# A change to a kernel

A Trainium2 kernel in raw Bass. Each change is traced through the code before it is run; then its result is given, and at the end why.

## The inputs

From the reference program:

~~~python
D_MODEL = 1024
BATCH = 1
SEQ = 256
DEPTH = 2
N_EVEN = (DEPTH + 1) // 2
N_ODD = DEPTH // 2
MEM_LEN = 256
NORM_EPS = 1e-6
MLA_HEADS = 8
MLA_NOPE = 64
MLA_ROPE = 32
MLA_QK = MLA_NOPE + MLA_ROPE
MLA_V = 64
MLA_Q_RANK = 384
MLA_KV_RANK = 256
ROPE_BASE = 10000.0
Q_BLOCK = 128
RW_HEADS = 8
RW_HEAD = 64
RW_DIM = RW_HEADS * RW_HEAD
RW_DECAY_LORA = 64
RW_AAA_LORA = 64
RW_GATE_LORA = 128
RW_LN_EPS = 64e-5
MLA_IN = MLA_Q_RANK + MLA_KV_RANK + MLA_ROPE
RW_IN = 3 * RW_DIM + RW_DECAY_LORA + RW_AAA_LORA + RW_GATE_LORA
EVEN_IN = MLA_IN + RW_IN
EVEN_MIX = MLA_HEADS * MLA_V + RW_DIM
SSM_INNER = 2 * D_MODEL
SSM_HEAD = 64
SSM_HEADS = SSM_INNER // SSM_HEAD
SSM_GROUPS = 4
SSM_STATE = 128
SSM_CONV = 4
SSM_CHUNK = 256
SSM_CONV_DIM = SSM_INNER + 2 * SSM_GROUPS * SSM_STATE
ODD_IN = SSM_INNER + SSM_CONV_DIM + SSM_HEADS
X_HEADS = 4
X_HEAD = 128
X_DIM = X_HEADS * X_HEAD
FFN_HIDDEN = -((-8 * D_MODEL) // (3 * 256)) * 256
EPS = 1e-6
CONV_WIDTH = 4
LRU_BLOCKS = 8
def setup_inputs(seed=0):
    out = dict(first_inputs(seed))
    for name, value in second_inputs(seed + 1).items():
        if name != "x":
            out[name + "_2"] = value
    return out
def setup_inputs(seed=0):
    import zlib
    import numpy as np
    out = dict(_drawn_inputs(seed))
    spreads = {}
    factors = {'mla_q_norm': 3.19,
     'mla_q_hnorm': 3.383,
     'mla_k_hnorm': 4.449,
     'xa_norm_x': 3.919,
     'xa_norm_mem': 2.769,
     'xa_q_hnorm': 3.499,
     'xa_k_hnorm': 3.944,
     'ln_mix_2': 2.69,
     'ln_ffn_2': 2.677,
     'e_lru_b_a_2': 8.0,
     'e_lru_b_i_2': 4.09,
     'e_q_norm_2': 8.0,
     'e_k_norm_2': 8.0,
     'e_sinks_2': 24.368,
     'o_out_norm_2': 21.594}
    for name, (base, spread) in spreads.items():
        noise = np.random.default_rng([zlib.crc32(name.encode()), seed]).standard_normal(out[name].shape)
        drawn = base * np.exp(spread * noise) if base else spread * noise
        out[name] = jnp.asarray(drawn.astype(out[name].dtype))
    for name, factor in factors.items():
        out[name] = (out[name] * factor).astype(out[name].dtype)
    return out
~~~

## The kernel

This version passes the check below. Parts that the changes do not touch are left out, as marked.

~~~python
from contextlib import ExitStack
import numpy as np
import concourse.bass as bass
from concourse import mybir
F32 = mybir.dt.float32
F32R = mybir.dt.float32r
I32 = mybir.dt.int32
U32 = mybir.dt.uint32
ALU = mybir.AluOpType
ACT = mybir.ActivationFunctionType
AX = mybir.AxisListType.X
P = 128
T = 256
TT = T // P
D = 1024
KD = D // P
EPS = 1e-6
NEG = -1e30
LEVELS = [2, 4, 8, 16, 32, 64]
BANKS = 8
BANK = 512
SLOTS = 4
SLOT = 4096
# ... lines 24 to 28 left out
def shape_constants():
# ... lines 30 to 33 left out
    parts = {}
# ... lines 35 to 56 left out
    at, where = 0, {}
# ... lines 58 to 69 left out
ROW_PARAMS = [
# ... lines 71 to 75 left out
    at, where = 0, {}
    for name, layer, n in table:
# ... lines 78 to 83 left out
def laid_out_params(inputs):
    cols = [np.asarray(inputs[name][layer]).reshape(-1, P).T for name, layer, _ in COLUMN_PARAMS]
    cols.append(np.asarray(inputs["o_router_2"][0]).reshape(KD, P, 8).transpose(1, 0, 2).reshape(P, KD * 8))
    rows = [np.asarray(inputs[name][layer]).reshape(1, -1) for name, layer, _ in ROW_PARAMS]
# ... lines 88 to 90 left out
        self.new_semaphore, self.engine, self.sem, self.count = new_semaphore, engine, None, 0
    def enter(self, stage):
        self.sem, self.count = self.new_semaphore(f"{stage}_{self.engine}_done"), 0
    def tick(self):
        self.count += 1
        return self.sem, 1
    def at(self):
        return self.sem, self.count
class Bank:
    def __init__(self, ap):
        self.ap, self.free = ap, None
class Slot:
    def __init__(self, ap, low, sem):
        self.ap, self.low, self.sem, self.loads, self.free, self.lent = ap, low, sem, 0, None, False
def build(nc, a, out, stages=None):
    with ExitStack() as ctx:
        def new_semaphore(name):
# ... lines 108 to 113 left out
        xT_sb = sb("xT", KD * T)
        memT_sb = sb("memT", KD * T)
        ring_base = nc.sbuf_base
        ring = sb("ring", SLOTS * SLOT)
        ring_low = nc.alloc_sbuf_tensor_at("ring_low", [P, SLOTS * SLOT], F32R, offset=ring_base)
        SMALL = -(-(COLUMNS + ROWS + TT) // 8) * 8
        small = sb("small_tensors", SMALL)
        params_landed = new_semaphore("params_landed"), 3 * 16
        def column_param(name, layer=0):
            at, n = COLUMN_AT[name, layer]
            return small[:, at:at + n]
        def row_param(name, layer=0):
            at, n = ROW_AT[name, layer]
# ... lines 127 to 130 left out
        psum = ctx.enter_context(nc.psum_tensor("banks", [P, BANKS * BANK], F32))
        h = h_sb[:].rearrange("p (t d) -> p t d", t=TT)
        xT = xT_sb[:].rearrange("p (k t) -> p k t", t=T)
# ... lines 134 to 141 left out
        memT = memT_sb[:].rearrange("p (k t) -> p k t", t=T)
# ... lines 143 to 145 left out
        ident = const("ident")
        banks = [Bank(psum[:, b * BANK:(b + 1) * BANK]) for b in range(BANKS)]
        turn = [0]
        def take_bank():
            turn[0] += 1
            return banks[(turn[0] - 1) % BANKS]
        part_turn = {}
        def take_bank_of(n, first):
            part_turn[first] = part_turn.get(first, -1) + 1
# ... lines 155 to 160 stand in the diff
            top[0] += cols
            assert top[0] <= ARENA, top[0]
            return ap if dt == F32 else ap.bitcast(dt)
        def split_room(name, cols):
# ... lines 165 to 167 left out
            assert top[0] <= ARENA, top[0]
# ... lines 169 to 174 left out
        def room3(n, m):
            return room(n * m).rearrange("p (n m) -> p n m", m=m)
        V, S, M, G = (Lane(new_semaphore, n) for n in ("vector", "scalar", "tensor", "gpsimd"))
        block = ctx.enter_context(nc.Block())
        waited = {}
        def unseen(eng, *marks):
            for m in marks:
                if isinstance(m, list):
                    yield from unseen(eng, *m)
                elif m is not None and m[1] > waited.get((eng.engine, m[0].name), 0):
# ... lines 185 to 191 left out
            def _(dve):
                for due in unseen(dve, before):
                    dve.wait_ge(*due)
            @block.scalar
            def _(act):
                for due in unseen(act, before):
                    act.wait_ge(*due)
            @block.tensor
            def _(pe):
                for due in unseen(pe, before):
                    pe.wait_ge(*due)
            @block.gpsimd
            def _(pool):
                for due in unseen(pool, before):
                    pool.wait_ge(*due)
            top[0] = keep
        class Params:
            def __init__(self, stage, by_sync=False):
                self.sem, self.loads, self.by_sync = new_semaphore(f"{stage}_params_landed"), 0, by_sync
            def load(self, dst, src):
                self.loads += 1
                if self.by_sync:
                    @block.sync
                    def _(sp):
                        sp.dma_start(dst, src, allow_slow_non_contiguous=True).then_inc(self.sem, 16)
                    return dst
                @block.gpsimd
                def _(pool):
                    pool.dma_start(dst, src, allow_slow_non_contiguous=True).then_inc(self.sem, 16)
                return dst
            def rows(self, src, n):
# ... lines 223 to 225 left out
        def take_slot():
# ... lines 227 to 230 left out
        def load_weights(src, shape3):
            slot = take_slot()
# ... lines 233 to 236 left out
            def _(sp):
                for due in unseen(sp, slot.free):
                    sp.wait_ge(*due)
                sp.dma_start(view, src.rearrange("(k p) n -> p k n", p=shape3[0])).then_inc(slot.sem, 16)
            slot.loads += 1
            return slot, view, low, (slot.sem, 16 * slot.loads)
        def transpose_tiles(src, n_k, ready, dst, gain=None, gain_ready=None):
            marks = []
            for k0 in range(0, n_k, 2):
# ... lines 246 to 256 left out
                turned = M.at()
                if gain is None:
                    @block.scalar
                    def _(act):
                        act.wait_ge(*turned)
                        act.copy(dst[:, k0:k0 + len(ks), :],
                                 bank.ap[:, 0:len(ks) * T].rearrange("p (k t) -> p k t", t=T)).then_inc(*S.tick())
                    bank.free = S.at()
                else:
                    @block.vector
                    def _(dve):
                        for due in unseen(dve, gain_ready):
                            dve.wait_ge(*due)
                        dve.wait_ge(*turned)
# ... lines 271 to 275 left out
        def transpose_split(src, n_k, ready, high, low, gain, gain_ready):
            for k0 in range(0, n_k, 2):
# ... lines 278 to 288 left out
                turned = M.at()
                part = lambda k: bank.ap[:, (k - k0) * T:(k - k0 + 1) * T]
                @block.scalar
                def _(act):
                    for due in unseen(act, gain_ready):
                        act.wait_ge(*due)
                    act.wait_ge(*turned)
# ... lines 296 to 317 left out
            def _(pool):
                for due in unseen(pool, ready):
                    pool.wait_ge(*due)
                pool.tensor_tensor(x, x, const("minus_half")[:, 0:n], ALU.pow).then_inc(*G.tick())
            return G.at()
        def row_rstd(src, n, ready, eps=EPS):
# ... lines 324 to 335 left out
            def _(dve):
                dve.wait_ge(*summed)
                dve.tensor_scalar(rstd, rstd, 1.0 / n, eps, ALU.mult, ALU.add).then_inc(*V.tick())
            return rstd, reciprocal_root(rstd, TT, V.at())
        def norm_rows(src, n, ready, eps=EPS):
            rstd, have = row_rstd(src, n, ready, eps)
            scaled = room3(TT, n)
# ... lines 343 to 349 left out
        def norm_turned(src, n, ready, dst, gain, gain_ready):
            scaled, have = norm_rows(src, n, ready)
# ... lines 352 to 354 left out
        def project(lhs, n_k, w, n_cols, ready, take, first_col=0, rows=P, loaded=None):
            chunk = 512 if n_k <= 8 else 256
            for c0 in range(0, n_cols, chunk):
                n = min(chunk, n_cols - c0)
                if loaded is None:
                    slot, view, _, landed = load_weights(w[:, first_col + c0:first_col + c0 + n], (rows, n_k, n))
                else:
                    slot, view, _, landed = loaded
# ... lines 363 to 376 left out
        def split_piece(view, low_view, shape, landed, after=None):
# ... lines 378 to 382 left out
            def _(act):
                for due in unseen(act, landed, piece_free[at], after):
                    act.wait_ge(*due)
                act.copy(high, view).then_inc(*S.tick())
# ... lines 387 to 390 left out
                    def _(dve):
                        dve.wait_ge(*rounded)
                        dve.tensor_tensor(low_view, view, high.bitcast(F32), ALU.subtract).then_inc(*V.tick())
                    return V.at()
                @block.gpsimd
                def _(pool):
                    pool.wait_ge(*rounded)
                    pool.tensor_tensor(low_view, view, high.bitcast(F32), ALU.subtract).then_inc(*G.tick())
# ... lines 399 to 405 left out
        def project_parts(lhs, n_k, w, n_cols, ready, take, first_col=0, after=None, during={}):
            rows = P
# ... lines 408 to 414 left out
            def split_one(i):
                c0, n, k0, k1 = pieces[i]
# ... lines 417 to 422 left out
            for i, (c0, n, k0, k1) in enumerate(pieces):
# ... lines 424 to 426 left out
                slot, _, low, _ = slot_of_chunk[c0]
# ... lines 428 to 444 left out
        def project_few(w, first_col, n, ready, dst):
            slot, view, low, landed = load_weights(w[:, first_col:first_col + n], (P, KD, n))
# ... lines 447 to 460 left out
            def _(act):
                act.wait_ge(*have)
                act.copy(turned_sb[0:n, :], bank.ap[0:n, 0:T]).then_inc(*S.tick())
# ... lines 464 to 475 left out
            def _(dve):
                dve.wait_ge(*have)
                dve.tensor_copy(dst, bank2.ap[:, 0:TT * n].rearrange("p (t n) -> p t n", t=TT)).then_inc(*V.tick())
# ... lines 479 to 481 left out
        def copy_out(dst):
            def take(ps, mark, t, c0, n):
# ... lines 484 to 486 left out
                    def _(act):
                        act.wait_ge(*mark)
                        act.copy(dst[:, t, c0:c0 + n], ps).then_inc(*S.tick())
                    return S.at()
                @block.vector
                def _(dve):
                    dve.wait_ge(*mark)
                    dve.tensor_copy(dst[:, t, c0:c0 + n], ps).then_inc(*V.tick())
# ... lines 495 to 498 left out
            def _(dve):
                dve.wait_ge(*mark)
                dve.tensor_tensor(h[:, t, c0:c0 + n], h[:, t, c0:c0 + n], ps, ALU.add).then_inc(*V.tick())
            return V.at()
        def both():
            return [V.at(), S.at()]
# ... lines 505 to 516 left out
        def head_norm(x, n_heads, width, ready, gain, scratch):
# ... lines 518 to 540 left out
        def attention(q, k, v, heads, d, dv, scale, y, ready, mask=None, causal=False, sink=None):
# ... lines 542 to 545 left out
            def turn_qk(i):
# ... lines 547 to 557 left out
                turned = M.at()
                @block.scalar
                def _(act):
                    for due in unseen(act, turned, qk_used.get(i - 2)):
                        act.wait_ge(*due)
                    act.copy(qk[0:d, :], bank.ap[0:d, :]).then_inc(*S.tick())
                bank.free = S.at()
                copied[i] = S.at()
            def scores(i):
# ... lines 567 to 580 left out
                def _(dve):
# ... lines 582 to 586 left out
                    else:
                        dve.tensor_scalar(b["s"], bank.ap, scale, None, ALU.mult).then_inc(*V.tick())
# ... lines 589 to 607 left out
            def turn_weights(i):
# ... lines 609 to 629 left out
                turned = M.at()
                p_used[i] = M.at()
                @block.scalar
                def _(act):
                    for due in unseen(act, turned, pt_used.get(i - 2)):
                        act.wait_ge(*due)
                    act.copy(b["pt"], bank.ap).then_inc(*S.tick())
# ... lines 637 to 668 left out
        def invert(groups):
            r4 = lambda ap: ap.rearrange("p (g n) -> p g n", g=4)
            wide = lambda ap: ap.unsqueeze(1).to_broadcast([P, 4, P])
            for g in groups:
                @block.vector
                def _(dve):
# ... lines 675 to 679 left out
                    dve.tensor_tensor(r4(g["X"]), r4(g["X"]), wide(ident), ALU.add).then_inc(*V.tick())
                    dve.tensor_tensor(r4(g["XT"]), r4(g["XT"]), wide(ident), ALU.add).then_inc(*V.tick())
                g["N"].free = V.at()
                g["have"] = V.at()
            for n, s in enumerate(LEVELS):
                for g in groups:
# ... lines 686 to 702 left out
                    @block.scalar
                    def _(act):
                        for due in unseen(act, g.get("y_used")):
                            act.wait_ge(*due)
# ... lines 707 to 720 stand in the diff
                                pe.matmul(bz.ap[:, c], g["XT"][:, c], g["Y"][:, c], start=True, stop=True)
                            last = pe.matmul(bzt.ap[:, c], g["Y"][:, c], g["XT"][:, c], start=True, stop=True)
                        last.then_inc(*M.tick())
                    have = M.at()
                    g["y_used"] = M.at()
                    @block.vector
                    def _(dve):
                        dve.wait_ge(*have)
                        if not final:
                            dve.tensor_tensor(g["X"], g["X"], bz.ap, ALU.add).then_inc(*V.tick())
                        dve.tensor_tensor(g["XT"], g["XT"], bzt.ap, ALU.add).then_inc(*V.tick())
                    if not final:
                        bz.free = V.at()
                    bzt.free = V.at()
                    g["have"] = V.at()
        def mla_and_rwkv():
            QR, KVR, RO, NO, HD = 384, 256, 32, 64, 96
            H = 8
            RW = 512
            MI = QR + KVR + RO
            IN = MI + 3 * RW + 256
            g_in, g_q, g_kv = (column_param(n) for n in ("ev_norm", "mla_q_norm", "mla_kv_norm"))
# ... lines 743 to 745 left out
            proj = room3(TT, IN)
            y = room3(TT, D)
            keep = top[0]
            normed = norm_turned(h, D, None, x_parts, g_in, params_landed)
            project_parts(x_parts, KD, a["ev_w_in"][0], IN, normed, copy_out(proj))
            have = both()
            uq = load_weights(a["mla_w_uq"][0], (P, 3, H * HD))
            ukv = load_weights(a["mla_w_ukv"][0], (P, 2, H * 128))
            @block.vector
            def _(dve):
                dve.wait_ge(rest_sem, 16)
            @block.scalar
            def _(act):
                act.wait_ge(rest_sem, 16)
            @block.tensor
            def _(pe):
                pe.wait_ge(rest_sem, 16)
            @block.gpsimd
# ... lines 764 to 770 stand in the diff
            q = room3(TT, H * HD)
            kv = room3(TT, H * 128)
            k = room3(TT, H * HD)
            ang = room3(TT, 16)
# ... lines 775 to 778 left out
            def _(dve):
                dve.wait_ge(*params_landed)
# ... lines 781 to 805 left out
            def _(act):
                act.wait_ge(*reduced)
                for x in tables:
                    act.activation(x, x, ACT.Sin).then_inc(*S.tick())
# ... lines 810 to 827 stand in the diff
            @block.gpsimd
            def _(pool):
                for due in unseen(pool, kv_have):
                    pool.wait_ge(*due)
                for t in range(TT):
                    pool.tensor_copy(kh[t][:, :, 0:NO], kvh[t][:, :, 0:NO]).then_inc(*G.tick())
                    pool.tensor_copy(kh[t][:, :, NO:HD], proj[:, t, QR + KVR:MI].unsqueeze(1).to_broadcast([P, H, RO])
                                     ).then_inc(*G.tick())
            k_have = G.at()
            done_k = head_norm(flat(k), TT * H, HD, k_have, gh_k, scratch)
# ... lines 838 to 844 left out
            attention(lambda t, i: qh[t][:, i, :], lambda t, i: kh[t][:, i, :], lambda t, i: kvh[t][:, i, NO:128],
                      H, HD, 64, HD ** -0.5, lambda i: y[:, :, i * 64:(i + 1) * 64], rotated,
                      mask=const("causal"), causal=True)
            rwkv(proj[:, :, MI:IN], y[:, :, RW:2 * RW], keep, loaded)
# ... lines 849 to 864 stand in the diff
            names = ("rw_w0", "rw_a0", "rw_k_k", "rw_k_a", "rw_ln_g", "rw_ln_b")
# ... lines 866 to 874 stand in the diff
            shift_sem = new_semaphore("rwkv_shift_landed")
            EVEN = 113
            @block.vector
            def _(dve):
                for due in unseen(dve, slot.free):
                    dve.wait_ge(*due)
                dve.memset(prev[0:1, 0, :], 0.0).then_inc(*V.tick())
            zeroed = V.at()
            @block.sync
            def _(sp):
                for due in unseen(sp, have, slot.free):
                    sp.wait_ge(*due)
                sp.dma_start(prev[1:EVEN, :, :], p[0:EVEN - 1, :, :]).then_inc(shift_sem, 16)
# ... lines 888 to 894 stand in the diff
                        dve.wait_ge(*due)
                    dve.wait_ge(*par.landed())
                    dve.wait_ge(*zeroed)
                    dve.tensor_tensor(prev, prev, p, ALU.subtract).then_inc(*V.tick())
                    dve.wait_ge(*V.at())
# ... lines 900 to 907 stand in the diff
            enter("rwkv", keep)
            par, rows, r_k, w2a2, g2, dead_rows = loaded
            shifted = None
            decay, lr, gate, kk = (room3(TT, RW) for _ in range(4))
            base = top[0]
            r, k, v = (p[:, :, i * RW:(i + 1) * RW] for i in range(3))
            lora = p[:, :, 3 * RW:]
            @block.scalar
            def _(act):
                for due in unseen(act, shifted):
# ... lines 918 to 923 left out
            for j, w in enumerate(widths):
                bank = take_bank()
                @block.tensor
                def _(pe):
# ... lines 928 to 930 left out
                    for t in range(TT):
                        last = pe.transpose(bank.ap[0:w, t * P:(t + 1) * P], lora[:, t, j * 64:j * 64 + w], ident)
                    last.then_inc(*M.tick())
                turned = M.at()
                @block.vector
                def _(dve):
                    for due in unseen(dve, shifted):
                        dve.wait_ge(*due)
                    dve.wait_ge(*turned)
                    dve.tensor_copy(lT[0:w, j, :], bank.ap[0:w, 0:T]).then_inc(*V.tick())
                bank.free = V.at()
            turned = V.at()
            for j, (w, dst, bias) in enumerate(((64, decay, rows["rw_w0"]), (64, lr, rows["rw_a0"]), (128, gate, None))):
                wt = w2a2[j] if j < 2 else g2
                for t in range(TT):
                    bank = take_bank()
                    @block.tensor
                    def _(pe):
                        for due in unseen(pe, bank.free):
                            pe.wait_ge(*due)
                        pe.wait_ge(*turned)
                        pe.wait_ge(*par.landed())
# ... lines 953 to 964 left out
            def _(act):
                act.wait_ge(*have)
                act.activation(decay, decay, ACT.Sigmoid).then_inc(*S.tick())
                act.activation(lr, lr, ACT.Sigmoid).then_inc(*S.tick())
            sig = S.at()
            scratch = room3(TT, RW)
# ... lines 971 to 974 left out
            def _(dve):
                dve.wait_ge(*sig)
                dve.tensor_scalar(decay, decay, -float(np.exp(-0.5)), None, ALU.mult).then_inc(*V.tick())
                dve.tensor_tensor(kk, k, both_tiles(rows["rw_k_k"]), ALU.mult).then_inc(*V.tick())
                dve.wait_ge(*V.at())
                dve.tensor_tensor(scratch, kk, kk, ALU.mult).then_inc(*V.tick())
                dve.wait_ge(*V.at())
                dve.tensor_reduce(norm, by_head(scratch), AX, ALU.add).then_inc(*V.tick())
                dve.wait_ge(*V.at())
                dve.tensor_scalar(norm, norm, 1e-24, None, ALU.max).then_inc(*V.tick())
                dve.tensor_scalar(scratch, lr, 1.0, None, ALU.subtract).then_inc(*V.tick())
                dve.wait_ge(*V.at())
                dve.tensor_tensor(scratch, scratch, both_tiles(rows["rw_k_a"]), ALU.mult).then_inc(*V.tick())
                dve.wait_ge(*V.at())
                dve.scalar_tensor_tensor(out=k, in0=scratch, scalar=1.0, in1=k, op0=ALU.add, op1=ALU.mult).then_inc(*V.tick())
# ... lines 990 to 992 left out
            def _(dve):
                dve.wait_ge(*root)
                dve.tensor_tensor(by_head(kk), by_head(kk), norm.unsqueeze(2).to_broadcast([P, TT * H, N]),
                                  ALU.mult).then_inc(*V.tick())
            have_kk = V.at()
            up, down = room3(TT, RW), room3(TT, RW)
            for t in range(TT):
                bank = take_bank()
                @block.tensor
                def _(pe):
                    for due in unseen(pe, bank.free, log_decay):
                        pe.wait_ge(*due)
                    pe.matmul(bank.ap, const("upto_mid"), decay[:, t, :], start=True, stop=True).then_inc(*M.tick())
                have = M.at()
                @block.scalar
                def _(act):
                    act.wait_ge(*have)
                    act.activation(up[:, t, :], bank.ap, ACT.Exp).then_inc(*S.tick())
                    act.activation(down[:, t, :], bank.ap, ACT.Exp, scale=-1.0).then_inc(*S.tick())
                @block.vector
                def _(dve):
# ... lines 1014 to 1016 left out
                    dve.tensor_tensor(scratch[:, t, :], bank.ap, decay[:, t, :], ALU.subtract).then_inc(*V.tick())
# ... lines 1018 to 1020 left out
            def _(act):
                act.wait_ge(*excl)
                act.activation(scratch, scratch, ACT.Exp).then_inc(*S.tick())
# ... lines 1024 to 1037 left out
            def _(act):
                act.wait_ge(*have)
                act.activation(carry[0:N, :], bank.ap[0:N, 0:H], ACT.Exp).then_inc(*S.tick())
# ... lines 1041 to 1062 left out
            scaled = V.at()
# ... lines 1064 to 1073 left out
            scaled = V.at()
# ... lines 1075 to 1082 left out
            for t in range(TT):
                groups = []
                for g in range(2):
# ... lines 1086 to 1089 left out
                    for j, i in enumerate(heads):
# ... lines 1091 to 1099 left out
                        turned = M.at()
# ... lines 1101 to 1155 left out
                    def _(act):
                        act.wait_ge(*have)
                        act.copy(w["rhs"], bank.ap[:, 0:256]).then_inc(*S.tick())
# ... lines 1159 to 1172 left out
                    def _(act):
                        act.wait_ge(*have)
                        act.copy(w["sa"], bank.ap[:, 0:256]).then_inc(*S.tick())
# ... lines 1176 to 1200 left out
                    def _(act):
                        act.wait_ge(*have)
                        act.copy(y[:, t, hv], bank.ap[:, 0:256]).then_inc(*S.tick())
# ... lines 1204 to 1256 left out
        def project_turned(w, first_col, n_tiles, ready, take):
            behind = []
            for c0 in range(0, n_tiles, 4):
                slot, view, _, landed = load_weights(w[:, first_col + c0 * P:first_col + (c0 + 4) * P], (P, KD, 4 * P))
# ... lines 1261 to 1278 left out
        def project_turned_parts(w, first_col, n_tiles, ready, take):
            behind, split, parts_ready, loaded = [], {}, {}, {}
            def split_one(i):
                c0, j = i // 4 * 4, i % 4
# ... lines 1283 to 1289 left out
            for i in range(n_tiles):
                run_ahead(i, n_tiles, split_one, split, parts_ready)
                slot, _, low, _ = loaded[i // 4 * 4]
# ... lines 1293 to 1311 left out
        def conv_project(w, first_col, n_tiles, taps, bias, params_ready, ready, func, finish, turned_by=project_turned):
# ... lines 1313 to 1315 left out
            def take(i, ps, mark):
# ... lines 1317 to 1357 left out
            def _(act):
                act.wait_ge(*have)
                act.activation(e, e, ACT.Exp, scale=-1.0).then_inc(*S.tick())
            have = S.at()
            @block.vector
            def _(dve):
                dve.wait_ge(*have)
                dve.tensor_scalar(w, e, 1.0, None, ALU.add).then_inc(*V.tick())
            have = V.at()
            @block.scalar
            def _(act):
                act.wait_ge(*have)
                act.activation(lw, w, ACT.Ln).then_inc(*S.tick())
# ... lines 1371 to 1388 left out
        def mamba():
# ... lines 1390 to 1397 left out
            normed = norm_turned(h, D, None, x_parts, g_in, params_landed)
# ... lines 1399 to 1405 left out
            def finish(i, squash, done, free, keep_mark):
# ... lines 1407 to 1411 left out
                def turn():
# ... lines 1413 to 1420 left out
                    turned = M.at()
                    @block.scalar
                    def _(act):
                        act.wait_ge(*turned)
                        act.copy(x[:, :, i * P:(i + 1) * P], bank.ap[:, 0:T].rearrange("p (t n) -> p t n", t=TT)).then_inc(*S.tick())
# ... lines 1426 to 1437 left out
                def _(dve):
                    for due in unseen(dve, dt_have):
                        dve.wait_ge(*due)
                    dve.tensor_tensor(dt, dt, wide(dtb), ALU.add).then_inc(*V.tick())
                @block.scalar
                def _(act):
                    act.activation(alog, alog, ACT.Exp).then_inc(*S.tick())
# ... lines 1445 to 1471 left out
            scaled = G.at()
# ... lines 1473 to 1481 left out
            def _(act):
                for due in unseen(act, z_have):
                    act.wait_ge(*due)
                act.activation(z, z, ACT.Silu).then_inc(*S.tick())
# ... lines 1486 to 1497 left out
                def _(act):
                    act.wait_ge(*have)
                    act.copy(cb[g], bank.ap[:, 0:384]).then_inc(*S.tick())
# ... lines 1501 to 1531 left out
                def _(act):
                    act.wait_ge(*have)
                    act.activation(seg[b], seg[b], ACT.Exp).then_inc(*S.tick())
# ... lines 1535 to 1592 left out
            def _(dve):
                dve.wait_ge(*summed)
                dve.tensor_scalar(r, r, 1.0 / 512, EPS, ALU.mult, ALU.add).then_inc(*V.tick())
            root = reciprocal_root(r, TT * GR, V.at())
            @block.vector
            def _(dve):
                dve.wait_ge(*root)
                dve.tensor_tensor(y8, y8, r.unsqueeze(2).to_broadcast([P, TT * GR, 512]), ALU.mult).then_inc(*V.tick())
            have = V.at()
            yT = [in_three(nc.alloc_sbuf_tensor_at(f"mamba_y_{part}", [P, 16 * T], F32R, offset=arena_base + 4 * at))
                  for part, at in (("high", x_at), ("low", xdt_at))]
            turned = transpose_split(y, 16, have, *yT, g_out, None)
            project_parts(yT, 16, a["od_w_out"][0], D, turned, add_to_h, after=have)
        def cumulate(x, n, ready):
# ... lines 1607 to 1618 left out
            def _(dve):
                dve.wait_ge(*have)
                dve.tensor_copy(cum, bank.ap[:, 0:2 * n].rearrange("p (t n) -> p t n", t=TT)).then_inc(*V.tick())
# ... lines 1622 to 1625 left out
            def _(pe):
# ... lines 1627 to 1629 left out
                for t in range(TT):
                    last = pe.transpose(bank.ap[0:n, t * P:(t + 1) * P], cum[:, t, :], ident)
                last.then_inc(*M.tick())
            have = M.at()
            @block.vector
            def _(dve):
                dve.wait_ge(*have)
                dve.tensor_copy(cumT[0:n, :], bank.ap[0:n, 0:T]).then_inc(*V.tick())
            bank.free = V.at()
# ... lines 1639 to 1686 stand in the diff
            sg = [room(T) for _ in range(4)]
            hid = [room(T) for _ in range(4)]
            hh, hl = ([split_room(f"{stage}_hidden{j}_{part}", T) for j in range(4)] for part in ("high", "low"))
            xh, xl = (split_room(f"{stage}_x_{part}", KD * T).rearrange("p (k t) -> p k t", t=T)
                      for part in ("high", "low"))
            scaled, scaled_ready = norm_rows(h, D, None)
            normed = transpose_split(scaled, KD, scaled_ready, xh, xl, g, params_landed)
# ... lines 1694 to 1697 left out
            up_done, silu_done, product_done, hh_done, hl_done, down_done = (
                new_semaphore(f"{stage}_{n}_done") for n in ("up", "silu", "product", "hidden_high", "hidden_low", "down"))
            up_high, up_low, down_high, down_low = (
                new_semaphore(f"{stage}_{n}_done") for n in ("up_high", "up_low", "down_high", "down_low"))
# ... lines 1702 to 1704 left out
            wg, wu, wd = ([cut(u, *part) for u in units] for part in ((0, 2048, 256), (2048, 4096, 256), (4096, 6144, D)))
            gate_w, up_w, down_w = ([(cut(high[b], *part), cut(low[b], *part)) for b in range(2)]
                                    for part in ((0, 2048, 256), (2048, 4096, 256), (4096, 6144, D)))
            up_banks, acc = banks[0:4], banks[4:8]
            ring_before = [s.free for s in slots]
            banks_before = [b.free for b in banks]
            def run(body, eng):
                assert steps % 4 == 2
# ... lines 1713 to 1717 left out
            def _(sp):
                for due in unseen(sp, ring_before):
                    sp.wait_ge(*due)
                def up_columns(i, b):
                    c = i * (4 * P) + b * (2 * P)
                    if not (isinstance(i, int) and i == 0):
                        sp.wait_ge(up_done, i * 4 + (2 * b - 2))
                    sp.dma_start(wg[b], src("gate", c).rearrange("(k p) n -> p k n", p=P)).then_inc(up_landed[b], 16)
                    sp.dma_start(wu[b], src("up", c).rearrange("(k p) n -> p k n", p=P)).then_inc(up_landed[b], 16)
                def body(i, first, count):
                    for b in range(count // 2):
# ... lines 1729 to 1731 left out
                        if not first:
                            sp.wait_ge(down_done, i * 4 + (2 * b - 2))
                        sp.dma_start(wd[b], src("down", c).rearrange("(k p) n -> p k n", p=P)).then_inc(down_landed[b], 16)
# ... lines 1735 to 1737 left out
            def _(pe):
                for due in unseen(pe, normed, banks_before):
                    pe.wait_ge(*due)
                def up(i, first, j):
# ... lines 1742 to 1744 left out
                    ps = up_banks[j].ap
# ... lines 1746 to 1754 left out
                def down(i, j, start=False, stop=False):
# ... lines 1756 to 1759 left out
                    for t in range(TT):
                        for n in range(2):
                            rows, cols = slice(t * P, (t + 1) * P), slice(n * 512, (n + 1) * 512)
# ... lines 1763 to 1776 left out
            def _(act):
                def up_parts(i, b):
# ... lines 1779 to 1781 left out
                    for n in range(2):
                        c = slice(n * 2048, (n + 1) * 2048)
                        act.copy(high[b][:, c], units[b][:, c]).then_inc(up_high, 1)
                def body(i, first, count):
                    if first:
                        up_parts(0, 0)
                    for j in range(count):
# ... lines 1789 to 1796 left out
                        act.copy(hh[j], hid[j]).then_inc(hh_done, 1)
                        if j % 2 == 1:
                            act.wait_ge(down_landed[b], i * 16 + 16)
                            act.copy(high[b][:, 4096:6144], units[b][:, 4096:6144]).then_inc(down_high, 1)
# ... lines 1801 to 1838 left out
        def experts_by_tile():
# ... lines 1840 to 1854 left out
            rows = room3(TT, D)
# ... lines 1856 to 1858 left out
            def _(dve):
                dve.wait_ge(*have)
                for t in range(TT):
                    dve.tensor_scalar(rows[:, t, :], h[:, t, :], rstd[:, t:t + 1], None, ALU.mult).then_inc(*V.tick())
            normed = transpose_tiles(rows, KD, V.at(), xT, g_col, params_landed)
            @block.vector
            def _(dve):
                dve.wait_ge(*normed)
                dve.wait_ge(*par_row.landed())
                dve.tensor_tensor(rows, rows, g_row.unsqueeze(1).to_broadcast([P, TT, D]), ALU.mult).then_inc(*V.tick())
# ... lines 1869 to 1898 left out
            def _(act):
                act.wait_ge(*have)
                act.activation(w2, w2, ACT.Exp).then_inc(*S.tick())
# ... lines 1902 to 2004 left out
            SLOTS_HERE = 7
# ... lines 2006 to 2010 left out
            landed = [new_semaphore(f"moe_raw{s}_landed") for s in range(SLOTS_HERE)]
# ... lines 2012 to 2023 left out
            def _(sp):
                for due in unseen(sp, ring_before, before_moe):
                    sp.wait_ge(*due)
                def body(i, first):
                    e = sp.value_load(expert_row[0:1, bass.ds(i, 1)], min_val=0, max_val=E - 1)
                    for u in range(HALVES):
                        p, c = pieces[u // 2]
                        part, s = u % 2, u % SLOTS_HERE
# ... lines 2032 to 2046 left out
            def _(pe):
# ... lines 2048 to 2054 left out
                def combine_products(i):
                    pe.wait_ge(sems["y_done"], i + 1)
                    for n in range(4):
                        t, half = n // 2, n % 2
# ... lines 2059 to 2216 left out
        def lru_and_window():
# ... lines 2218 to 2222 left out
            gq, gk, sinks = (row_param(n) for n in ("e_q_norm_2", "e_k_norm_2", "e_sinks_2"))
# ... lines 2224 to 2226 left out
            def _(dve):
                dve.memset(blocks_a, 0.0).then_inc(*V.tick())
                dve.memset(blocks_i, 0.0).then_inc(*V.tick())
            zeroed = V.at()
            @block.gpsimd
            def _(pool):
                pool.wait_ge(*zeroed)
# ... lines 2234 to 2240 left out
            def _(dve):
                dve.wait_ge(*params_landed)
                dve.tensor_scalar(lam, lam, -1.0, None, ALU.mult).then_inc(*V.tick())
# ... lines 2244 to 2253 left out
            HK = H + KVH
# ... lines 2255 to 2269 left out
                def _(act):
                    act.wait_ge(*mark)
                    act.activation(gate[:, i, :], ps, ACT.Gelu_apprx_tanh).then_inc(*S.tick())
# ... lines 2273 to 2324 left out
            def _(act):
                act.wait_ge(*have)
                act.activation(root, root, ACT.Sqrt).then_inc(*S.tick())
# ... lines 2328 to 2345 left out
        def deltanet():
            H, N, W = 8, 128, 1024
# ... lines 2348 to 2372 left out
                    def _(act):
                        act.wait_ge(*turned)
                        act.copy(qkv[:, :, i * P:(i + 1) * P], bank.ap[:, 0:T].rearrange("p (t n) -> p t n", t=TT)).then_inc(*S.tick())
# ... lines 2376 to 2388 left out
                def _(dve):
                    for due in unseen(dve, small_have):
                        dve.wait_ge(*due)
                    dve.tensor_tensor(ld, gab[:, :, W:W + H], wide(dtb), ALU.add).then_inc(*V.tick())
# ... lines 2393 to 2411 left out
                def _(act):
                    act.wait_ge(*mark)
                    act.activation(gab[:, t, c0:c0 + n], ps, ACT.Silu).then_inc(*S.tick())
# ... lines 2415 to 2458 left out
            def _(act):
                act.wait_ge(*have)
                act.activation(grow, cum, ACT.Exp).then_inc(*S.tick())
                act.activation(to_end, to_end, ACT.Exp).then_inc(*S.tick())
# ... lines 2463 to 2476 left out
            def _(dve):
                dve.wait_ge(*have)
                dve.tensor_copy(cumT[0:H, :], bank.ap[0:H, 0:T]).then_inc(*V.tick())
                dve.tensor_copy(betaT[0:H, :], bank.ap[0:H, T:2 * T]).then_inc(*V.tick())
# ... lines 2481 to 2528 left out
                    def _(act):
                        act.wait_ge(*have)
                        act.activation(w["DT"], w["DT"], ACT.Exp).then_inc(*S.tick())
# ... lines 2532 to 2670 left out
            def _(dve):
                for due in unseen(dve, V.at(), gate_have):
                    dve.wait_ge(*due)
                dve.tensor_tensor(y, y, gab[:, :, 0:W], ALU.mult).then_inc(*V.tick())
# ... lines 2675 to 2682 left out
        def _(sp):
            sp.dma_start(h, a["x"][0].rearrange("(t p) d -> p t d", p=P)).then_inc(x_sem, 16)
            sp.dma_start(consts[:, CONSTANTS.shape[1] - 16:], a["constants"][:, CONSTANTS.shape[1] - 16:]).then_inc(const_sem, 16)
            sp.dma_start(consts[:, 0:FIRST], a["constants"][:, 0:FIRST]).then_inc(const_sem, 16)
# ... lines 2687 to 2695 left out
        def _(dve):
            dve.wait_ge(const_sem, 32)
            dve.wait_ge(x_sem, 16)
        @block.scalar
        def _(act):
            act.wait_ge(x_sem, 16)
        @block.tensor
        def _(pe):
            pe.wait_ge(const_sem, 32)
        @block.gpsimd
        def _(pool):
            pool.wait_ge(const_sem, 32)
# ... lines 2708 to 2735 left out
        last = [lane.at() for lane in (V, S, M, G) if lane.count]
# ... lines 2737 to 2747 left out
    columns, rows = laid_out_params(inputs)
# ... lines 2749 to 2758 left out
~~~

## The check

Each version is built for the chip and then run in the instruction-level simulator with its race detector on. The run must end, and the outputs must be finite and agree with the reference within bounds. A version can fail by a data race, a semaphore race, a deadlock, NaN or inf, wrong values, a read of memory that it has not written, or a refusal by the build. The simulator fills memory that was never written with NaN and refuses most reads of bytes that still belong to an earlier tile.

## Change 1, to the kernel above

~~~diff
--- before.py
+++ after.py
@@ -155,6 +155,8 @@
             return banks[first + part_turn[first] % n]
         slots = [Slot(ring[:, s * SLOT:(s + 1) * SLOT], ring_low[:, s * SLOT:(s + 1) * SLOT], new_semaphore(f"ring{s}_landed")) for s in range(SLOTS)]
         slot_turn = [0]
+        memory_slot = slots[SLOTS - 1]
+        memory_kv = memory_slot.ap.rearrange("p (l t n) -> p l t n", l=2, t=TT)
         top = [0]
         def room(cols, dt=F32):
             ap = arena[:, top[0]:top[0] + cols]
@@ -707,14 +709,14 @@
                         act.wait_ge(*have)
                         act.copy(g["Y"], bank.ap).then_inc(*S.tick())
                     bank.free = S.at()
-                    have = S.at()
+                    g["y_have"] = S.at()
+                final = n == len(LEVELS) - 1
+                for g in groups:
                     bz, bzt = take_bank(), take_bank()
-                    final = n == len(LEVELS) - 1
                     @block.tensor
                     def _(pe):
-                        for due in unseen(pe, bz.free, bzt.free):
+                        for due in unseen(pe, bz.free, bzt.free, g["y_have"]):
                             pe.wait_ge(*due)
-                        pe.wait_ge(*have)
                         for j in range(4):
                             c = slice(j * P, (j + 1) * P)
                             if not final:
@@ -764,7 +766,7 @@
             def _(pool):
                 pool.wait_ge(rest_sem, 16)
             top[0] = 14200
-            memory_once()
+            mem_ready = memory_once()
             top[0] = keep
             cqT = room(3 * T).rearrange("p (k t) -> p k t", t=T)
             ckvT = room(2 * T).rearrange("p (k t) -> p k t", t=T)
@@ -810,18 +812,24 @@
             rope_ready = S.at()
             before_norms = top[0]
             write_shift = rwkv_shift(proj[:, :, MI:IN], have)
-            loaded, mu, mu_slot = rwkv_load(have)
+            loaded, mu = rwkv_load(have, uq[0])
             top[0] = before_norms
-            n1 = norm_turned(proj[:, :, 0:QR], QR, have, cqT, g_q, params_landed)
-            write_shift(loaded[0], mu, mu_slot)
+            s1, s1_ready = norm_rows(proj[:, :, 0:QR], QR, have)
+            s2, s2_ready = norm_rows(proj[:, :, QR:QR + KVR], KVR, have)
+            n1 = transpose_tiles(s1, 3, s1_ready, cqT, g_q, params_landed)
+            n2 = transpose_tiles(s2, 2, s2_ready, ckvT, g_kv, params_landed)
+            shifted = write_shift(loaded[0], mu)
             project(cqT, 3, a["mla_w_uq"][0], H * HD, n1, copy_out(q), loaded=uq)
             q_have = both()
+            uq[0].free = [uq[0].free, shifted]
             scratch = room(TT * H * HD).rearrange("p (n m) -> p n m", m=HD)
             flat = lambda x: x.rearrange("p t (h n) -> p (t h) n", n=HD)
-            n2 = norm_turned(proj[:, :, QR:QR + KVR], KVR, have, ckvT, g_kv, params_landed)
             done_q = head_norm(flat(q), TT * H, HD, q_have, gh_q, scratch)
             project(ckvT, 2, a["mla_w_ukv"][0], H * 128, n2, copy_out(kv), loaded=ukv)
             kv_have = both()
+            for layer in range(2):
+                for half in range(2):
+                    memory_product(layer, half, mem_ready[layer], shifted)
             kvh = [kv[:, t, :].rearrange("p (h n) -> p h n", h=H) for t in range(TT)]
             qh = [q[:, t, :].rearrange("p (h n) -> p h n", h=H) for t in range(TT)]
             kh = [k[:, t, :].rearrange("p (h n) -> p h n", h=H) for t in range(TT)]
@@ -849,16 +857,14 @@
             y_have = both()
             turned = transpose_split(y, KD, y_have, *x_parts, None, None)
             project_parts(x_parts, KD, a["ev_w_out"][0], D, turned, add_to_h, after=y_have)
-        def rwkv_load(have):
+        def rwkv_load(have, shared):
             RW = 512
             par = Params("rwkv", by_sync=True)
-            slot = take_slot()
-            slot.lent = True
             @block.sync
             def _(sp):
-                for due in unseen(sp, have, slot.free):
+                for due in unseen(sp, have):
                     sp.wait_ge(*due)
-            mu = par.load(slot.ap[:, 0:3 * RW + 256], a["rw_mu"][0].partition_broadcast(P))
+            mu = par.load(shared.ap[:, SLOT - 3 * RW - 256:SLOT], a["rw_mu"][0].partition_broadcast(P))
             top[0] = ARENA - 3 * RW - 7 * RW
             w2a2 = [par.load(room(RW)[0:64, :], a[n][0]) for n in ("rw_w2", "rw_a2")]
             g2 = par.load(room(RW), a["rw_g2"][0])
@@ -866,9 +872,10 @@
             dead_rows = arena[:, top[0]:top[0] + 4 * RW]
             rows = {n: par.rows(a[n][0], RW) for n in names}
             r_k = par.rows(a["rw_r_k"][0].rearrange("h n -> (h n)"), RW)
-            return (par, rows, r_k, w2a2, g2, dead_rows), mu, slot
+            return (par, rows, r_k, w2a2, g2, dead_rows), mu
         def rwkv_shift(p, have):
             slot = take_slot()
+            assert slot is memory_slot
             slot.lent = True
             wide = p.shape[2]
             prev = slot.ap[:, 0:TT * wide].rearrange("p (t n) -> p t n", t=TT)
@@ -888,7 +895,7 @@
                 for t in range(TT):
                     sp.dma_start(prev[EVEN:P, t, :], p[EVEN - 1:P - 1, t, :]).then_inc(shift_sem, 16)
                 sp.dma_start(prev[0:1, 1, :], p[P - 1:P, 0, :]).then_inc(shift_sem, 16)
-            def write(par, mu, mu_slot):
+            def write(par, mu):
                 @block.vector
                 def _(dve):
                     for due in unseen(dve, (shift_sem, 64)):
@@ -900,8 +907,7 @@
                     dve.tensor_tensor(prev, prev, mu.unsqueeze(1).to_broadcast([P, TT, wide]), ALU.mult).then_inc(*V.tick())
                     dve.wait_ge(*V.at())
                     dve.tensor_tensor(p, p, prev, ALU.add).then_inc(*V.tick())
-                slot.free = mu_slot.free = V.at()
-                slot.lent = mu_slot.lent = False
+                return V.at()
             return write
         def rwkv(p, y, keep, loaded):
             RW, H, N = 512, 8, 64
@@ -1639,48 +1645,81 @@
             return {"ap": cumT, "ready": V.at()}, {"ap": cum, "ready": copied}
         def cross(layer):
             H, N = 4, 128
-            g_x, g_m = column_param("xa_norm_x", layer), column_param("xa_norm_mem", layer)
+            g_x = column_param("xa_norm_x", layer)
             gq, gk = row_param("xa_q_hnorm", layer), row_param("xa_k_hnorm", layer)
             enter(f"cross{layer}")
             q = room3(TT, H * N)
-            kv = room3(TT, 2 * H * N)
+            kv = memory_kv[:, layer]
             y = room3(TT, H * N)
             yT = room(4 * T).rearrange("p (k t) -> p k t", t=T)
-            mT = room(KD * T).rearrange("p (k t) -> p k t", t=T)
-            @block.vector
-            def _(dve):
-                dve.wait_ge(*params_landed)
-                for k in range(KD):
-                    dve.tensor_scalar(mT[:, k, :], memT[:, k, :], g_m[:, k:k + 1], None, ALU.mult).then_inc(*V.tick())
-            m_have = V.at()
-            scaled, scaled_ready = norm_rows(h, D, None)
-            project(mT, KD, a["xa_wkv"][layer], 2 * H * N, m_have, copy_out(kv))
-            kv_have = both()
-            normed = transpose_tiles(scaled, KD, scaled_ready, xT, g_x, params_landed)
-            project(xT, KD, a["xa_wq"][layer], H * N, normed, copy_out(q))
-            q_have = both()
+            normed = norm_turned(h, D, None, xT, g_x, params_landed)
             scratch = room(TT * H * N).rearrange("p (n m) -> p n m", m=N)
             parts = {}
             for t in range(TT):
                 kt = kv[:, t, 0:H * N].rearrange("p (h n) -> p h n", n=N)
-                parts[t] = head_norm(kt, H, N, [kv_have, V.at()], gk, scratch[:, 0:H, :])
+                parts[t] = head_norm(kt, H, N, [V.at()], gk, scratch[:, 0:H, :])
+            project(xT, KD, a["xa_wq"][layer], H * N, normed, copy_out(q))
+            q_have = both()
             q_done = head_norm(q.rearrange("p t (h n) -> p (t h) n", n=N), TT * H, N, [q_have, V.at()], gq, scratch)
             have = attention(lambda t, i: q[:, t, i * N:(i + 1) * N], lambda t, i: kv[:, t, i * N:(i + 1) * N],
                              lambda t, i: kv[:, t, (H + i) * N:(H + i + 1) * N], H, N, N, N ** -0.5,
                              lambda i: y[:, :, i * N:(i + 1) * N], [q_done, parts[1]])
             turned = transpose_tiles(y, 4, have, yT)
+            if layer == 1:
+                memory_slot.free, memory_slot.lent = [M.at(), V.at()], False
             project(yT, 4, a["xa_wo"][layer], D, turned, add_to_h)
         def memory_once():
             mem = room3(TT, D)
             par = Params("mem")
             par.load(mem, a["mem"][0].rearrange("(t p) d -> p t d", p=P))
             rstd, have = row_rstd(mem, D, par.landed())
+            gains = [column_param("xa_norm_mem", layer) for layer in range(2)]
             @block.vector
             def _(dve):
                 dve.wait_ge(*have)
                 for t in range(TT):
                     dve.tensor_scalar(mem[:, t, :], mem[:, t, :], rstd[:, t:t + 1], None, ALU.mult).then_inc(*V.tick())
-            return transpose_tiles(mem, KD, V.at(), memT)
+            scaled = V.at()
+            for k0 in range(0, KD, 2):
+                bank = take_bank()
+                @block.tensor
+                def _(pe):
+                    for due in unseen(pe, bank.free, scaled):
+                        pe.wait_ge(*due)
+                    for k in (k0, k0 + 1):
+                        for t in range(TT):
+                            at = (k - k0) * T + t * P
+                            last = pe.transpose(bank.ap[:, at:at + P], mem[:, t, k * P:(k + 1) * P], ident)
+                    last.then_inc(*M.tick())
+                turned = M.at()
+                part = lambda k: bank.ap[:, (k - k0) * T:(k - k0 + 1) * T]
+                @block.scalar
+                def _(act):
+                    for due in unseen(act, params_landed):
+                        act.wait_ge(*due)
+                    act.wait_ge(*turned)
+                    for k in (k0, k0 + 1):
+                        act.activation(xT[:, k, :], part(k), ACT.Identity, scale=gains[0][:, k:k + 1]).then_inc(*S.tick())
+                read = S.at()
+                @block.vector
+                def _(dve):
+                    for due in unseen(dve, params_landed):
+                        dve.wait_ge(*due)
+                    dve.wait_ge(*read)
+                    for k in (k0, k0 + 1):
+                        dve.tensor_scalar(memT[:, k, :], part(k), gains[1][:, k:k + 1], None, ALU.mult).then_inc(*V.tick())
+                bank.free = [V.at(), S.at()]
+            return S.at(), V.at()
+        def memory_product(layer, half, ready, after):
+            def take(ps, mark, t, c0, n):
+                @block.scalar
+                def _(act):
+                    for due in unseen(act, mark, after):
+                        act.wait_ge(*due)
+                    act.copy(memory_kv[:, layer, t, half * 512:(half + 1) * 512], ps).then_inc(*S.tick())
+                return S.at()
+            project((xT, memT)[layer], KD, a["xa_wkv"][layer], 512, ready, take, first_col=half * 512)
+            return S.at()
         def swiglu(stage, gain, src, n_pairs):
             g = column_param(*gain)
             enter(stage)
~~~

### Trace

1. Hunks, in order.
   - `memory_slot = slots[3]`, with `memory_kv` as a [P, 2, 2, 1024] view of it.
   - `invert`: the group loop is cut in two, and `have` becomes `g["y_have"]`.
   - `mla_and_rwkv`: keeps `mem_ready`; `mu` goes into the `uq` slot; both latent norms run first; `uq[0].free` is extended; four `memory_product` calls are added.
   - `rwkv_load`, `rwkv_shift` and `write`: slot handling.
   - `cross`: K and V come from `memory_kv`; `mT` and the wkv projection are gone; slot 3 is released at layer 1.
   - `memory_once`: transposes go to `xT` and `memT` with both gains.
   - `memory_product` is new.

2. Does `assert slot is memory_slot` hold? IN = 672 + 1536 + 256 = 2464. With 8 k-tiles and a 4096-column slot, a chunk is 512 columns, so five loads use slots 0, 1, 2, 3, 0. `uq` then takes slot 1, `ukv` slot 2 and the shift slot 3. The bodies of `take_slot` and `project_parts` are left out, but this count satisfies the assertion.

3. Does `mu` fit beside `uq`? `uq` is 3 x 768 = 2304 columns. `mu` occupies SLOT - 1536 - 256 = 2304 to 4096, which is 1792 columns. The ranges touch without overlap. The SP stream already waited on slot 1's `free` before loading `uq`, so the earlier weights are gone when `mu` is written.

4. Who protects `mu` until it is read? No `take_slot` lies between `rwkv_load` and `uq[0].free = [uq[0].free, shifted]`, since both projections use `loaded=`. `unseen` descends into lists, so the next load of slot 1 waits for the tensor engine and for the last shift addition. `shifted` depends on `par` and `shift_sem`, whose DMAs sit earlier in the SP stream. No cycle forms.

5. `memory_product`: four full 8 x 512 loads take slots 0, 1, 2, then 0, as 3 is lent. Destination columns are `half * 512` with c0 = 0, so K is 0:512 and V is 512:1024 of each token tile. Together they fill 2 x 2 x 1024 = 4096 columns. Slot 3 still held `prev`; is it overwritten early? Each copy runs `for due in unseen(act, mark, after)` with `after = shifted`, and `shifted` follows the final `tensor_tensor(p, p, prev, ALU.add)`. Closed.

6. `memory_once`, PSUM side. PE fills a bank; ACT waits for `turned`, reads it and writes `xT`; DVE waits for `read`, then reads the same bank for `memT`. The Trainium skill's PSUM page says that two engines on one bank and quadrant collide even when both only read; `dve.wait_ge(*read)` keeps them apart. `bank.free = [V.at(), S.at()]` covers both. The [P, 1] fp32 gains are legal operands, and both engines wait for `params_landed`.

7. Are `xT` and `memT` free then? If `x_parts` shares `xT`, its last readers are the input projection's matmuls. Those precede the new transposes, and ACT writes only after `turned`. The skill's TensorE page states that MATMULs complete in program order. Between here and `memory_product`, the printed lines never write `xT`. The output projection later writes `x_parts` after its own PE transposes, hence after the memory matmuls. `memT` had to survive that projection in the earlier version.

8. Arena. `mem` is at 14200 to 16248. Rooms before the norms: 6976 + 768 + 512 + 1536 + 2048 + 1536 + 32 = 13408, plus small tables. `s1` (768) and `s2` (512) therefore run across `mem`. Can they be written while PE reads `mem`? DVE now waits for `read` and ACT for `turned` of all four rounds, so later writes of either follow the last transpose. Gpsimd's root waits on a mark derived from them. The scratch (1536) ends near 17000. The `rwkv` parameters start at ARENA - 5120; `swiglu` alone lays out 12288 columns of high parts beside its other rooms if `high` is in the arena, which suggests an arena well above 21500, but its value is not printed.

9. `norm_rows` twice, then both transposes: sources QR and QR:QR+KVR are outside MI:IN, which the shift changes. `s1` and `s2` stay allocated together. `cqT` and `ckvT` are both written before their projections.

10. `invert`. Each group keeps its own `y_have`, an ACT mark issued after the Y copy. The second loop waits for it and for `bz.free` and `bzt.free`. Total takes per level remain three per group. XT is updated only after that group's product, and `g["have"]` gates the next level. If groups shared one Y buffer the new order would overwrite it; the allocation is left out, but `g.get("y_used")` per group points to separate buffers. The removed `pe.wait_ge(*have)` is replaced by the `y_have` mark.

11. `cross`. The kv writes are ACT copies from the first stage; `enter` makes all four engines wait for `before`. The removed waits include `m_have` and `kv_have`, both for work no longer there. The first `head_norm` waits for `V.at()`, after the gain multiplies of `norm_turned`, so its scratch cannot disturb a pending transpose even if that room was reclaimed. K is normalised in place once per layer, on different slices. Attention still waits for `q_done` and `parts[1]`.

12. Does slot 3 survive until layer 1? The FFN between the crosses uses the ring directly: `ring_before = [s.free for s in slots]`. Its units are 6144 columns, as `(4096, 6144, D)` shows, and two make 12288 = 3 x 4096, exactly slots 0 to 2 when packed from the start. Where the units are cut is left out (1702 to 1704), so this is the open point. Mamba's loads use `take_slot`, which must skip a lent slot.

13. Does any projection need four slots at once? Run-ahead is by pieces, and three slots rotate; the exact depth is unseen.

14. Release: `[M.at(), V.at()]` is taken after attention and the y transposes, covering PE reads and DVE in-place work. Later loads into slot 3 wait for both.

15. No printed line gives a fault. The riskiest access is layer 1's K and V kept in slot 3 across the FFN's raw use of the ring, covered by the 6144-column units filling only 12288 columns. The next riskiest is the ACT copy over `prev`, closed by `unseen(act, mark, after)`. The change is expected to pass.

Verdict before the run: it passes the check (chance of passing: 80 in 100).

### Result

The version passed the check.

## Why change 1 passed

A near version failed with a data race:

~~~text
PsumBankConflict: PSUM bank conflict (core 0): Activation READ(banks) and the earlier DVE READ(banks) both use PSUM bank 6, partitions 0-31, and nothing orders them: the earlier instruction is DVE instruction #31 and engine Activation is only synchronized with DVE instructions through #29.
[cut]
~~~

From that version to this one:

~~~diff
--- before.py
+++ after.py
@@ -1701,9 +1701,10 @@
                     for k in (k0, k0 + 1):
                         act.activation(xT[:, k, :], part(k), ACT.Identity, scale=gains[0][:, k:k + 1]).then_inc(*S.tick())
+                read = S.at()
                 @block.vector
                 def _(dve):
                     for due in unseen(dve, params_landed):
                         dve.wait_ge(*due)
-                    dve.wait_ge(*turned)
+                    dve.wait_ge(*read)
                     for k in (k0, k0 + 1):
                         dve.tensor_scalar(memT[:, k, :], part(k), gains[1][:, k:k + 1], None, ALU.mult).then_inc(*V.tick())
~~~

The tightest place is `memory_once`. Each PSUM bank there holds two k-tiles of 256 columns (four 128 x 128 transposes) that ScalarE reads into `xT` with gain 0 and VectorE reads into `memT` with gain 1. The two reads overlap in bank and partitions, so both engines waiting only for `turned` is not enough.

In this version `read = S.at()` is taken after both activations and VectorE runs `dve.wait_ge(*read)` before its first `tensor_scalar`. `bank.free = [V.at(), S.at()]` then keeps the next PE writer behind both.

The near version had `dve.wait_ge(*turned)` instead, which orders VectorE after PE but not against ScalarE. Its message reports exactly that kind of pair: "Activation READ(banks) and the earlier DVE READ(banks)" on bank 6, partitions 0-31, with Activation synchronized only through DVE #29 while the read is #31. The pair is likely the activation and the `tensor_scalar` of one round; the message names no tensor other than `banks`.

The rule is in the message, and the Trainium skill's PSUM page agrees: two engines on one bank and quadrant at once collide, reads against reads included. On the chip that page gives status 1004 and mostly wrong data for the readers (this kernel not run there).

The trace in hindsight. The forecast was right. Step 6 decided it: it named read against read in one bank and closed it with `dve.wait_ge(*read)`, the only wait that differs from the near version. Step 15 ranks slot 3 across the FFN as riskiest, and does not name this bank; the near run shows how close it was. Recounted: five loads for 2464 columns, 2304 + 1792 = 4096 for `uq` and `mu`, 13408 columns before the tables, 5120 for the rwkv parameters. Steps 2, 7, 8, 10, 12 and 13 rested partly on left-out lines: `take_slot`, `x_parts`, ARENA, the Y buffers, the unit cuts, the run-ahead depth. The pass settles them for the simulator only.

To carry over. When a change lets ScalarE and VectorE both read one PSUM bank and quadrant, check that something orders one read after the other, since a common wait on the PE writer orders neither read against the other.
